# A change to a kernel

A Trainium2 kernel in raw Bass. Each change is traced through the code before it is run; then its result is given, and at the end why.

## The inputs

From the reference program:

~~~python
D_MODEL = 1024
BATCH = 1
SEQ = 1024
DEPTH = 1
HEAD_DIM = 64
CONV_WIDTH = D_MODEL // 2
CONV_K = 3
N_Q_HEADS = (D_MODEL // 2) // HEAD_DIM
N_KV_HEADS = 2
Q_PER_KV = N_Q_HEADS // N_KV_HEADS
ATTN_WIDTH = N_Q_HEADS * HEAD_DIM
KV_WIDTH = N_KV_HEADS * HEAD_DIM
MIX_WIDTH = CONV_WIDTH + ATTN_WIDTH
IN_WIDTH = 3 * CONV_WIDTH + ATTN_WIDTH + 2 * KV_WIDTH
WINDOW = 128
BLOCK = 128
N_BUCKETS = 32
MAX_DISTANCE = 128
N_EXPERTS = 32
TOP_K = 4
D_FF = D_MODEL
SWIGLU_LIMIT = 7.0
SWIGLU_ALPHA = 1.702
MOE_BLOCK = 128
EPS = 1e-5
kernel_name = "hymba_conv_swa_sink_t5_moe_block"
_drawn_inputs = setup_inputs
def setup_inputs(seed: int = 0) -> dict:
    key = jax.random.key(seed)
    ks = jax.random.split(key, 20)
    f32 = jnp.float32
    nrm = lambda k, shape, s: jax.random.normal(k, shape, f32) * s
    return {
        "x": nrm(ks[0], (BATCH, SEQ, D_MODEL), 1.0),
        "norm_mix": 1.0 + nrm(ks[1], (DEPTH, D_MODEL), 0.02),
        "w_in": nrm(ks[2], (DEPTH, D_MODEL, IN_WIDTH), D_MODEL ** -0.5),
        "b_in": nrm(ks[3], (DEPTH, IN_WIDTH), 0.02),
        "conv_w": nrm(ks[4], (DEPTH, CONV_K, CONV_WIDTH), CONV_K ** -0.5),
        "q_norm": 1.0 + nrm(ks[5], (DEPTH, HEAD_DIM), 0.02),
        "k_norm": 1.0 + nrm(ks[6], (DEPTH, HEAD_DIM), 0.02),
        "sinks": nrm(ks[7], (DEPTH, N_Q_HEADS), 1.0),
        "rel_bias": nrm(ks[8], (N_BUCKETS, N_Q_HEADS), 0.1),
        "out_norm_conv": 1.0 + nrm(ks[9], (DEPTH, CONV_WIDTH), 0.02),
        "out_norm_attn": 1.0 + nrm(ks[10], (DEPTH, ATTN_WIDTH), 0.02),
        "w_out": nrm(ks[11], (DEPTH, MIX_WIDTH, D_MODEL), MIX_WIDTH ** -0.5),
        "b_out": nrm(ks[12], (DEPTH, D_MODEL), 0.02),
        "norm_ffn": 1.0 + nrm(ks[13], (DEPTH, D_MODEL), 0.02),
        "w_router": nrm(ks[14], (DEPTH, D_MODEL, N_EXPERTS), D_MODEL ** -0.5),
        "b_router": nrm(ks[15], (DEPTH, N_EXPERTS), 0.01),
        "w1": nrm(ks[16], (DEPTH, N_EXPERTS, D_MODEL, 2 * D_FF), D_MODEL ** -0.5),
        "b1": nrm(ks[17], (DEPTH, N_EXPERTS, 2 * D_FF), 0.02),
        "w2": nrm(ks[18], (DEPTH, N_EXPERTS, D_FF, D_MODEL), D_FF ** -0.5),
        "b2": nrm(ks[19], (DEPTH, N_EXPERTS, D_MODEL), 0.02),
    }
def setup_inputs(seed=0):
    import zlib
    import numpy as np
    out = dict(_drawn_inputs(seed))
    spreads = {}
    factors = {'sinks': 5.325, 'b1': 6.852, 'b2': 7.921}
    for name, (base, spread) in spreads.items():
        noise = np.random.default_rng([zlib.crc32(name.encode()), seed]).standard_normal(out[name].shape)
        drawn = base * np.exp(spread * noise) if base else spread * noise
        out[name] = __import__('jax').numpy.asarray(drawn.astype(out[name].dtype))
    for name, factor in factors.items():
        out[name] = (out[name] * factor).astype(out[name].dtype)
    return out
~~~

## The kernel

This version passes the check below. Parts that the changes do not touch are left out, as marked.

~~~python
from contextlib import ExitStack
import numpy as np
import concourse.bass as bass
from concourse import mybir
ALU = mybir.AluOpType
ACT = mybir.ActivationFunctionType
F32 = mybir.dt.float32
BF16 = mybir.dt.bfloat16
I32 = mybir.dt.int32
U32 = mybir.dt.uint32
AX_X = mybir.AxisListType.X
P = 128
D = 1024
S = 1024
NB = S // P
KD = D // P
CW = 512
CC = CW // P
HD = 64
NH = 8
HALF = NH // 2
NKV = 2
AW = NH * HD
KVW = NKV * HD
QKV0 = 3 * CW
IN_W = 3 * CW + AW + 2 * KVW
NBUCKET = 32
MAX_DISTANCE = 128
NE = 32
TOP_K = 4
LIMIT = 7.0
ALPHA = 1.702
EPS = 1e-5
MASKED = -1e30
CAP = 256
SIZE_STEP = 8
SIZES = tuple(range(P, 209, SIZE_STEP)) + (CAP,)
PIECES = 12
P1 = 8
LOADS = PIECES // 2
PW = 256
REL_W = 384
C_ID, C_TRI, C_IOTA, C_ONES, C_E, C_PART, C_TOK, C_HOT = 0, 128, 256, 512, 640, 672, 673, 689
C_MASK = C_HOT + REL_W
C_FLIP = C_MASK + REL_W
C_W = C_FLIP + P
def constants():
    c = np.zeros((P, C_W), np.float32)
    p = np.arange(P)
    c[:, C_ID:C_ID + P] = np.eye(P)
    c[:, C_TRI:C_TRI + P] = p[:, None] < p[None, :]
    c[:, C_IOTA:C_IOTA + CAP] = np.arange(CAP)
    c[:, C_ONES:C_ONES + P] = 1.0
    c[:, C_E:C_E + NE] = np.arange(NE)
    c[:, C_PART] = p
    tok = p[:, None] + P * np.arange(NB)[None, :]
    c[:, C_TOK:C_TOK + NB] = tok // 32
    c[:, C_TOK + NB:C_TOK + 2 * NB] = tok % 32
    half = NBUCKET // 2
    rel = 255 - np.arange(REL_W)
    n = np.maximum(rel, 1).astype(np.float32)
    large = half + (np.log(n / half) / np.log(MAX_DISTANCE / half) * (NBUCKET - half)).astype(np.int32)
# ... lines 63 to 68 left out
    def __init__(self, sem, unit=1, credit=0):
        self.sem, self.unit, self.credit = sem, unit, credit
    def of(self, t):
        n = t + (1 + self.credit)
        return n if self.unit == 1 else n * self.unit
class Steps:
    def __init__(self, sem, per):
        self.sem, self.per, self.n = sem, per, 0
    def did(self, ins):
        ins.then_inc(self.sem, 1)
        self.n += 1
    def value(self, t):
        return t * self.per + self.n
# ... lines 82 to 85 left out
def head_of(s):
    return HALF * (s // HALF) + 2 * (s % 2) + s % HALF // 2
def mixer(nc, x_rows, out_rows, h2_rows, rel_rows, norm_mix, w_in, b_in, conv_w, q_norm, k_norm, sinks,
          rel_bias, out_norm_conv, out_norm_attn, w_out, b_out, norm_ffn, w_router, b_router, const,
          cst, picked, gates, before):
    ident = cst[:, C_ID:C_ID + P]
    with ExitStack() as ctx:
        def sb(name, shape, dt=F32):
            return ctx.enter_context(nc.sbuf_tensor(name, shape, dt))
        def ps(name, shape):
            return ctx.enter_context(nc.psum_tensor(name, shape, F32))
        all_sems = []
        def sem(name):
            all_sems.append(ctx.enter_context(nc.semaphore(name)))
            return all_sems[-1]
        credited = []
        def event(name, unit=1, credit=0):
            e = Event(sem(name), unit, credit)
            if credit:
                credited.append(e)
            return e
# ... lines 107 to 162 left out
        def cols(n):
            used[0] += n
            return small[:, used[0] - n:used[0]]
# ... lines 166 to 202 left out
        x_turned = [event("x_turned_a"), event("x_turned_b")]
# ... lines 204 to 281 left out
        def wait(eng, e, t):
            eng.wait_ge(e.sem, e.of(t))
        @block.sync
        def _(sp):
            w_rows = w_in[0].rearrange("(k p) n -> p k n", p=P)
            sp.dma_start(x_in[:], x_rows[0:P, :]).then_inc(x_loaded.sem, 16)
            for dst, src in early:
                sp.dma_start(dst, src).then_inc(early_loaded, 16)
            for i in range(2):
                part = slice(i * KD // 2, (i + 1) * KD // 2)
                sp.dma_start(w_in_sb[:, part, QKV0:IN_W], w_rows[:, part, QKV0:IN_W]).then_inc(qkv_w_loaded[i], 16)
            sp.dma_start(b_qkv_row[:], b_in[0, QKV0:IN_W].partition_broadcast(P)).then_inc(qkv_b_loaded, 16)
            sp.wait_ge(rel_made, 1)
            sp.dma_start(rel_rows, rel_row).then_inc(rel_stored, 16)
            def load_conv_w(c):
                for j in range(3):
                    first = j * CW + c * P
                    sp.dma_start(w_in_sb[:, :, first:first + P], w_rows[:, :, first:first + P]).then_inc(conv_w_loaded[c], 16)
            load_conv_w(0)
            sp.wait_ge(rel_stored, 16)
            slanted = bass.AP(tensor=rel_rows.tensor, offset=0, ap=[[1, P], [REL_W, NH], [1, 2 * P]])
            sp.dma_start(probs[:], slanted).then_inc(bias_loaded, 16)
            for c in range(1, CC):
                load_conv_w(c)
            for dst, src in late:
                sp.dma_start(dst, src).then_inc(late_loaded, 16)
            sp.dma_start(w_out_sb[:], w_out[0].rearrange("(k p) n -> p k n", p=P)).then_inc(out_w_loaded, 16)
            def load_block(n, rows):
                wait(sp, x_normed, n)
                sp.dma_start(x_in[:], rows).then_inc(x_loaded.sem, 16)
            def load_residual(t):
                wait(sp, x1_ready, t - 1)
                sp.dma_start(x_res[:], x_rows[bass.ds(t * P, P), :]).then_inc(res_loaded.sem, 16)
            with sp.Fori(0, NB - 1) as t:
                load_block(t, x_rows[bass.ds((t + 1) * P, P), :])
                load_residual(t)
            load_residual(NB - 1)
# ... lines 319 to 440 left out
            def mean(ss, ms, width):
                return nc.vector.tensor_scalar(ms, ss, 1.0 / width, EPS, ALU.mult, ALU.add)
# ... lines 443 to 496 left out
            def then_wait(t, ins):
                vstep.did(ins)
                dve.wait_ge(vstep.sem, vstep.value(t))
# ... lines 500 to 632 left out
            def turn_x(n, i):
                for k in range(4 * i, 4 * i + 4):
                    last = pe.transpose(ps_c[:, i, (k % 4) * P:(k % 4 + 1) * P], xn[:, k * P:(k + 1) * P], ident)
                last.then_inc(x_turned[i].sem, 1)
# ... lines 637 to 766 left out
                one_block(t, True)
            one_block(NB - 1, False)
def experts(nc, h2_rows, out_rows, w1, b1, w2, b2, cst, picked, gates, before):
    ident = cst[:, C_ID:C_ID + P]
    ones = cst[:, C_ONES:C_ONES + P]
    last_size = len(SIZES) - 1
    second_rows = ((SIZES.index(144), 16), (SIZES.index(192), 64), (last_size, P))
    with ExitStack() as ctx:
        def sb(name, shape, dt=F32):
            return ctx.enter_context(nc.sbuf_tensor(name, shape, dt))
        def ps(name, shape):
            return ctx.enter_context(nc.psum_tensor(name, shape, F32))
        def sem(name):
            return ctx.enter_context(nc.semaphore(name))
        credited = []
        def event(name, unit=1, credit=0):
            e = Event(sem(name), unit, credit)
            if credit:
                credited.append(e)
            return e
        def wait(eng, e, t):
            eng.wait_ge(e.sem, e.of(t))
        w_slot = sb("w_slot", [P, LOADS, KD, 2 * PW])
        b1T = sb("b1T", [P, 2 * P1, NE])
        b2T = sb("b2T", [P, KD, NE])
        b1_cur = sb("b1_cur", [P, 2 * P1])
        b2_cur = sb("b2_cur", [P, KD])
        place = sb("place", [P, NB, NE])
        gate_parts = sb("gate_parts", [P, NB, 3, NE], BF16)
        base_row = sb("base_row", [P, P])
        job_row = sb("job_row", [1, 2 * P], I32)
        jobs = sb("jobs", [1, 2], I32)
        iota_b = sb("iota_b", [P, CAP], BF16)
        place_cur = sb("place_cur", [P, NB])
        token = sb("token", [P, NB])
        match = sb("match", [P, NB, CAP], BF16)
        entry = sb("entry", [P, NB, 5], BF16)
        list_sb = sb("list_sb", [P, 2, 5])
        gate_next = sb("gate_next", [P, 2])
        idx_next = sb("idx_next", [P, 2], I32)
        gate_cur = sb("gate_cur", [P, 2])
        idx_cur = sb("idx_cur", [P, 2], I32)
        x_got = sb("x_got", [P, 2, D])
        xT = sb("xT", [P, KD, CAP])
        glu = sb("glu", [P, 3, CAP])
        lin = sb("lin", [P, 3, CAP])
        sig = sb("sig", [P, 3, CAP])
        act_T = sb("act_T", [P, P1, CAP])
        yT = sb("yT", [P, KD, CAP])
        b2_rows = yT[:].rearrange("p m n -> p (m n)")[:, 0:D]
        y_rows = sb("y_rows", [P, 2, D])
        carrier = sb("carrier", [P, 3])
        counts = sb("counts", [P, NE])
        rank = sb("rank", [P, NB, NE])
        other = sb("other", [P, NB, NE])
        n_jobs = sb("n_jobs", [P, NE])
        over = sb("over", [P, 2, NE])
        last_job = sb("last_job", [P, NE])
# ... lines 825 to 831 left out
        earlier = sb("earlier", [P, P])
        order = sb("order", [P, P])
        ends = sb("ends", [1, len(SIZES)], I32)
        narrow = sb("narrow", [P, 8])
        ps_unit = [ps(f"ps_unit{i}", [P, 2, CAP]) for i in range(3)]
        ps_list = ps("ps_list", [P, 512])
        ps_x = [ps(f"ps_x{i}", [P, 2, CAP]) for i in range(2)]
        ps_y = [ps(f"ps_y{i}", [P, 2, 2, P]) for i in range(2)]
        biases_turned = sem("biases_turned")
        biases_read = sem("biases_read")
        carrier_cleared = sem("carrier_cleared")
        buffers = sem("expert_buffers_cleared")
        counters_copied = sem("counters_copied")
        ranked = sem("ranked")
        fields_ready = sem("fields_ready")
        keys_spread = sem("keys_spread")
        order_ready = sem("order_ready")
        fields_spread = sem("fields_spread")
        table_ready = sem("table_ready")
        rstep = Steps(sem("routing_step"), 0)
        units_cleared = sem("units_cleared")
        place_taken = event("place_taken")
        entry_ready = event("entry_ready")
        matched = event("matched")
        gate_summed = event("gate_summed")
        listed = event("listed")
        list_read = event("list_read")
        idx_ready = event("idx_ready")
        gathered_a = event("gathered_a", 16)
        gathered_b = event("gathered_b", 16)
        x_turned = [event(f"x_rows_turned{i}") for i in range(4)]
        xT_ready = [event(f"xT_ready{i}") for i in range(4)]
        w_loaded = [event(f"w_loaded{i}", 16) for i in range(LOADS)]
        unit_done = [event(f"unit_done{p}", 1, 1) for p in range(PIECES)]
        unit_read = [event(f"unit_read{p}", 1, 1) for p in range(PIECES)]
        b1_ready = event("b1_ready")
        cur_ready = event("cur_ready")
        b2_ready = event("b2_ready")
        glu_ready = [event(f"glu_ready{p}") for p in range(P1)]
        sig_ready = [event(f"sig_ready{p}") for p in range(P1)]
        scaled = [event(f"scaled{p}") for p in range(P1)]
        act_ready = [event(f"act_ready{p}") for p in range(P1)]
        y_turned = [event(f"y_turned{i}") for i in range(4)]
        y_read = [event(f"y_read{i}", 1, 1) for i in range(4)]
        pool_moved = Event(sem("pool_moved"), 32, 1)
        carried = [event(f"carried{i}", 1, 1) for i in range(2)]
        TABLES = 4
        block = ctx.enter_context(nc.Block())
        def job_loop(eng):
            eng.wait_ge(table_ready, TABLES)
            n = eng.value_load(jobs[0:1, 0:1], min_val=1, max_val=NE + S * TOP_K // CAP)
            return eng.Fori(0, n)
        def expert_of(eng, q):
            return eng.value_load(job_row[0:1, bass.ds(q, 1)], min_val=0, max_val=NE - 1)
        def size_at(q):
            return job_row[0:1, bass.ds(q + P, 1)]
        def size_of(eng, q):
            return eng.value_load(size_at(q), min_val=0, max_val=last_size)
        @block.sync
        def _(sp):
            def load_pieces(i, e):
                w, first = (w1, 2 * i * PW) if 2 * i < P1 else (w2, (2 * i - P1) * PW)
                src = w[0, e, :, first:first + 2 * PW].rearrange("o (k p) f -> p (o k) f", p=P)
                sp.dma_start(w_slot[:, i, :, :], src).then_inc(w_loaded[i].sem, 16)
            sp.wait_ge(pool_moved.sem, 32)
            with job_loop(sp) as q:
                e = expert_of(sp, q)
                for i in range(LOADS):
                    wait(sp, unit_done[2 * i + 1], q - 1)
                    load_pieces(i, bass.ds(e, 1))
        @block.gpsimd
        def _(pool):
            pool.dma_start(y_rows[0:NE, :, :].rearrange("e h f -> e (h f)"), b1[0]).then_inc(pool_moved.sem, 16)
            pool.dma_start(b2_rows[0:NE, :], b2[0]).then_inc(pool_moved.sem, 16)
            for e in credited:
                pool.sem_inc(e.sem, e.unit * e.credit)
            nc.gpsimd.memset(carrier[:], 0.0).then_inc(carrier_cleared, 1)
            nc.gpsimd.memset(x_got[:], 0.0).then_inc(buffers, 1)
            pool.wait_ge(carrier_cleared, 1)
            def second_block(size, move):
                (small, a), (middle, b), (_, c) = second_rows
                with pool.If(size > small):
                    with pool.If(size > middle):
                        move(c)
                    with pool.Else():
                        move(b)
                with pool.Else():
                    move(a)
            def carry_wait(q, i):
                wait(pool, carried[i], q - 1)
                nc.gpsimd.tensor_tensor(carrier[:, i:i + 1], carrier[:, 2:3], carrier[:, 2:3],
                                        ALU.add).then_inc(carried[i].sem, 1)
            def get(done, i, n):
                nc.gpsimd.indirect_dma_start(
                    out=x_got[0:n, i, :], out_offset=None, in_=h2_rows,
                    in_offset=bass.IndirectOffsetOnAxis(ap=idx_next[0:n, i:i + 1], axis=0)).then_inc(done.sem, 16)
            def gather(t):
                get(gathered_a, 0, P)
                second_block(size_of(pool, t), lambda n: get(gathered_b, 1, n))
            def scatter(t):
                def put(i, n):
                    nc.gpsimd.indirect_dma_start(
                        out=out_rows, out_offset=bass.IndirectOffsetOnAxis(ap=idx_cur[0:n, i:i + 1], axis=0),
                        in_=y_rows[0:n, i, :], in_offset=None, compute_op=ALU.add).then_inc(pool_moved.sem, 16)
                put(0, P)
                second_block(size_of(pool, t), lambda n: put(1, n))
            pool.wait_ge(buffers, 1)
            wait(pool, idx_ready, 0)
            get(gathered_a, 0, P)
            get(gathered_b, 1, P)
            with job_loop(pool) as q:
                wait(pool, x_turned[3], q)
                wait(pool, idx_ready, q + 1)
                carry_wait(q, 0)
                gather(q + 1)
                wait(pool, pool_moved, q - 1)
                wait(pool, y_read[3], q)
                carry_wait(q, 1)
                scatter(q)
            pool.wait_ge(gathered_a.sem, 16)
            n = pool.value_load(jobs[0:1, 0:1], min_val=1, max_val=NE + S * TOP_K // CAP)
            wait(pool, pool_moved, n - 1)
        @block.scalar
        def _(act):
            nc.scalar.copy(iota_b[:], cst[:, C_IOTA:C_IOTA + CAP]).then_inc(counters_copied, 1)
            nc.scalar.copy(entry[:, :, 0], cst[:, C_TOK:C_TOK + NB]).then_inc(counters_copied, 1)
            nc.scalar.copy(entry[:, :, 1], cst[:, C_TOK + NB:C_TOK + 2 * NB]).then_inc(counters_copied, 1)
            for bank in (*(u[:].rearrange("p u n -> p (u n)") for u in ps_unit),
                         *(y[:].rearrange("p h u n -> p (h u n)") for y in ps_y)):
                nc.scalar.activation(bank, cst[:, 0:2 * CAP], ACT.Copy, scale=0.0).then_inc(units_cleared, 1)
            act.wait_ge(biases_read, 3)
            with job_loop(act) as q:
                e = expert_of(act, q)
                wait(act, unit_read[PIECES - 1], q - 1)
                nc.scalar.copy(b2_cur[:], b2T[:, :, bass.ds(e, 1)].rearrange("p m o -> p (m o)")).then_inc(b2_ready.sem, 1)
                for p in range(P1):
                    wait(act, glu_ready[p], q)
                    nc.scalar.activation(sig[:, p % 3, :], glu[:, p % 3, :], ACT.Sigmoid,
                                         scale=ALPHA).then_inc(sig_ready[p].sem, 1)
                wait(act, b2_ready, q)
                for p in range(P1, PIECES):
                    wait(act, unit_done[p], q)
                    for u in range(2):
                        m = 2 * (p - P1) + u
                        last = nc.scalar.activation(yT[:, m, :], ps_unit[p % 3][:, u, :], ACT.Identity,
                                                    bias=b2_cur[:, m:m + 1])
                    last.then_inc(unit_read[p].sem, 1)
        @block.vector
        def _(dve):
            v = nc.vector
            def then_wait(ins):
                rstep.did(ins)
                dve.wait_ge(rstep.sem, rstep.n)
            def match_tokens(t, e, base):
                v.tensor_scalar(place_cur[:], place[:, :, e].rearrange("p b o -> p (b o)"),
                                base, None, ALU.subtract).then_inc(place_taken.sem, 1)
                v.tensor_copy(entry[:, :, 2:5], gate_parts[:, :, :, e].rearrange("p b g o -> p b (g o)"))
                wait(dve, place_taken, t)
                for b in range(NB):
                    last = v.tensor_scalar(match[:, b, :], iota_b[:], place_cur[:, b:b + 1], None, ALU.is_equal)
                last.then_inc(matched.sem, 1)
            def read_list(t):
                wait(dve, listed, t)
                lists = ps_list[:, 0:10].rearrange("p (h f) -> p h f", h=2)
                v.tensor_copy(list_sb[:], lists).then_inc(list_read.sem, 1)
                wait(dve, list_read, t)
                v.scalar_tensor_tensor(out=idx_next[:], in0=list_sb[:, :, 0], scalar=32.0, in1=list_sb[:, :, 1],
                                       op0=ALU.mult, op1=ALU.add).then_inc(idx_ready.sem, 1)
                v.tensor_reduce(gate_next[:], list_sb[:, :, 2:5], AX_X, ALU.add).then_inc(gate_summed.sem, 1)
# ... lines 1001 to 1033 left out
            assert SIZES[:-1] == tuple(SIZES[0] + SIZE_STEP * i for i in range(last_size))
            then_wait(v.tensor_scalar(limits[:, 0, :], cst[:, C_IOTA:C_IOTA + last_size], float(SIZE_STEP), float(SIZES[0]),
                                      ALU.mult, ALU.add))
            then_wait(v.tensor_scalar(limits[:, 1, :], limits[:, 0, :], narrow[:, 4:5], None, ALU.is_lt))
            then_wait(v.tensor_reduce(fields[:, 1:2], limits[:, 1, :], AX_X, ALU.add))
            v.tensor_scalar(narrow[:, 5:6], narrow[:, 0:1], NE - 0.5, 4096.0, ALU.is_gt, ALU.mult)
            then_wait(v.scalar_tensor_tensor(out=narrow[:, 6:7], in0=fields[:, 1:2], scalar=-float(P), in1=job,
                                             op0=ALU.mult, op1=ALU.add))
            then_wait(v.tensor_tensor(order_key[:], narrow[:, 5:6], narrow[:, 6:7], ALU.add))
            then_wait(v.tensor_scalar(reached[:, 0, :], cst[:, C_IOTA:C_IOTA + len(SIZES)], float(P),
                                      float(P * (1 - last_size)), ALU.mult, ALU.add))
            v.tensor_scalar(reached[:, 1, :], reached[:, 0, :], order_key[:], None, ALU.is_gt).then_inc(fields_ready, 1)
            dve.wait_ge(keys_spread, 1)
            then_wait(v.tensor_scalar(earlier[:], ps_list[:, 2 * P:3 * P], order_key[:], None, ALU.is_lt))
            then_wait(v.tensor_reduce(order_rank[:], earlier[:], AX_X, ALU.add))
            v.tensor_copy(ends[:], ps_list[0:1, 3 * P:3 * P + len(SIZES)]).then_inc(table_ready, 1)
            v.tensor_scalar(order[:], cst[:, C_IOTA:C_IOTA + P], order_rank[:], None, ALU.is_equal).then_inc(order_ready, 1)
            dve.wait_ge(fields_spread, 1)
            v.tensor_copy(jobs[0:1, 0:1], last_job[0:1, NE - 1:NE]).then_inc(table_ready, 1)
            v.tensor_copy(job_row[:], ps_list[0:1, P:3 * P]).then_inc(table_ready, 1)
            v.tensor_copy(base_row[:], ps_list[:, 3 * P:4 * P]).then_inc(table_ready, 1)
            dve.wait_ge(table_ready, TABLES)
            match_tokens(0, bass.ds(expert_of(dve, 0), 1), base_row[:, 0:1])
            def read_xT(t, i):
                wait(dve, x_turned[i], t)
                v.tensor_copy(xT[:, 2 * i:2 * i + 2, :], ps_x[i % 2][:]).then_inc(xT_ready[i].sem, 1)
            def clip(q, p):
                wait(dve, unit_done[p], q)
                v.tensor_scalar(glu[:, p % 3, :], ps_unit[p % 3][:, 0, :], b1_cur[:, 2 * p:2 * p + 1], LIMIT,
                                ALU.add, ALU.min).then_inc(glu_ready[p].sem, 1)
                v.tensor_scalar(lin[:, p % 3, :], ps_unit[p % 3][:, 1, :], b1_cur[:, 2 * p + 1:2 * p + 2], LIMIT + 1.0,
                                ALU.add, ALU.min).then_inc(unit_read[p].sem, 1)
            def finish(q, p):
                wait(dve, sig_ready[p], q)
                v.tensor_tensor(sig[:, p % 3, :], sig[:, p % 3, :], glu[:, p % 3, :], ALU.mult).then_inc(scaled[p].sem, 1)
                wait(dve, scaled[p], q)
                v.scalar_tensor_tensor(out=act_T[:, p, :], in0=lin[:, p % 3, :], scalar=1.0 - LIMIT, in1=sig[:, p % 3, :],
                                       op0=ALU.max, op1=ALU.mult).then_inc(act_ready[p].sem, 1)
            def read_y(q, i):
                wait(dve, y_turned[i], q)
                for h in range(2):
                    last = v.tensor_scalar(y_rows[:, h, i * PW:(i + 1) * PW],
                                           ps_y[i % 2][:, h, :, :].rearrange("p u c -> p (u c)"),
                                           gate_cur[:, h:h + 1], None, ALU.mult)
                last.then_inc(y_read[i].sem, 1)
            dve.wait_ge(biases_turned, 1)
            turned = ps_x[0][:].rearrange("p a b -> p (a b)").rearrange("p (j u e) -> p j u e", u=2, e=NE)
            b1_units = b1T[:].rearrange("p (j u) e -> p j u e", u=2)
            v.tensor_copy(b1_units[:, :, 0, :], turned[:, :, 0, :]).then_inc(biases_read, 1)
            v.tensor_scalar(b1_units[:, :, 1, :], turned[:, :, 1, :], 1.0, None, ALU.add).then_inc(biases_read, 1)
            v.tensor_copy(b2T[:], ps_x[1][:].rearrange("p a b -> p (a b)")[:, 0:KD * NE].rearrange(
                "p (m e) -> p m e", e=NE)).then_inc(biases_read, 1)
            read_list(0)
            for i in range(4):
                read_xT(0, i)
            dve.wait_ge(biases_read, 3)
            with job_loop(dve) as q:
                e = expert_of(dve, q)
                e_next = expert_of(dve, q + 1)
                v.tensor_copy(b1_cur[:], b1T[:, :, bass.ds(e, 1)].rearrange("p m o -> p (m o)")).then_inc(b1_ready.sem, 1)
                wait(dve, b1_ready, q)
                for p in range(P1):
                    if p >= 1:
# ... lines 1097 to 1100 left out
                    if p == 3:
                        wait(dve, gate_summed, q)
                        wait(dve, pool_moved, q - 1)
                        v.tensor_copy(idx_cur[:], idx_next[:])
                        v.tensor_copy(gate_cur[:], gate_next[:]).then_inc(cur_ready.sem, 1)
                        wait(dve, cur_ready, q)
                        read_list(q + 1)
                finish(q, P1 - 1)
                for i in range(4):
                    if i >= 1:
                        read_y(q, i - 1)
                    read_xT(q + 1, i)
                read_y(q, 3)
        @block.tensor
        def _(pe):
            def list_tokens(t):
                wait(pe, matched, t)
                for h in range(2):
                    for b in range(NB):
                        last = pe.matmul(ps_list[:, 5 * h:5 * h + 5], match[:, b, h * P:(h + 1) * P], entry[:, b, :],
                                         start=(b == 0), stop=(b == NB - 1))
                last.then_inc(listed.sem, 1)
            def turn_x(t, i):
                if i == 0:
                    wait(pe, gathered_a, t)
                    wait(pe, gathered_b, t)
                if i >= 2:
                    wait(pe, xT_ready[i - 2], t)
                for c in range(2):
                    for h in range(2):
                        k = 2 * i + c
                        last = pe.transpose(ps_x[i % 2][:, c, h * P:(h + 1) * P], x_got[:, h, k * P:(k + 1) * P], ident)
                last.then_inc(x_turned[i].sem, 1)
            def turn_y(q, i, n):
                wait(pe, unit_read[P1 + i], q)
                wait(pe, y_read[(i + 2) % 4], q - 1 if i < 2 else q)
                for u in range(2):
                    for h in range(1 if n <= P else 2):
                        last = pe.transpose(ps_y[i % 2][:, h, u, :], yT[:, 2 * i + u, h * P:(h + 1) * P], ident)
                last.then_inc(y_turned[i].sem, 1)
            def piece(q, p, n):
# ... lines 1142 to 1145 left out
                for u in range(2):
                    for k in range(KD):
# ... lines 1148 to 1155 left out
                        last = pe.matmul(ps_unit[p % 3][:, u, 0:n], w, moving[:, k, 0:n],
                                         start=(k == 0), stop=(k == KD - 1))
                last.then_inc(unit_done[p].sem, 1)
            def run_job(q, n):
                for p in range(PIECES):
# ... lines 1161 to 1166 left out
                    if p > P1:
                        if p == PIECES - 1:
                            turn_x(q + 1, 2)
                        turn_y(q, p - P1 - 1, n)
                turn_x(q + 1, 3)
                turn_y(q, 3, n)
            def run_size(v, lo, hi):
                with pe.If(lo < hi):
                    with pe.Fori(lo, hi) as q:
                        run_job(q, SIZES[v])
            pe.matmul(ps_list[:, 0:NB * NE], cst[:, C_TRI:C_TRI + P], picked[:].rearrange("p b e -> p (b e)"),
                      start=True, stop=False)
            pe.matmul(ps_list[:, 0:NB * NE], ones, before[:, 0:NB, :].rearrange("p b e -> p (b e)"),
                      start=False, stop=True)
            pe.matmul(ps_list[:, NB * NE:NB * NE + NE], ones, before[:, NB, :], start=True, stop=True).then_inc(ranked, 1)
            pe.wait_ge(pool_moved.sem, 32)
            for m in range(2 * P1):
                first = (m // 2) * PW + m % 2
# ... lines 1185 to 1192 left out
            pe.matmul(ps_list[:, 3 * P:3 * P + len(SIZES)], ones, reached[:, 1, :], start=True,
                      stop=True).then_inc(keys_spread, 1)
            pe.wait_ge(order_ready, 1)
            for f in range(3):
# ... lines 1197 to 1199 left out
            list_tokens(0)
            pe.wait_ge(biases_read, 3)
            pe.wait_ge(units_cleared, 5)
            for i in range(4):
                turn_x(0, i)
            pe.wait_ge(table_ready, TABLES)
            most = NE + S * TOP_K // CAP
            at = [0] + [pe.value_load(ends[0:1, i:i + 1], min_val=0, max_val=most) for i in range(len(SIZES))]
            for i in range(len(SIZES)):
                run_size(last_size - i, at[i], at[i + 1])
def program(nc, x, norm_mix, w_in, b_in, conv_w, q_norm, k_norm, sinks, rel_bias, out_norm_conv,
            out_norm_attn, w_out, b_out, norm_ffn, w_router, b_router, w1, b1, w2, b2, const, out):
    x_rows = x.rearrange("o s d -> (o s) d")
    out_rows = out.rearrange("o s d -> (o s) d")
    h2_rows = nc.dram_tensor("h2_rows", (S, D), F32, kind="Internal").ap()
    rel_rows = nc.dram_tensor("rel_rows", (NH, REL_W), F32, kind="Internal").ap()
    with ExitStack() as ctx:
        cst = ctx.enter_context(nc.sbuf_tensor("cst", [P, C_HOT], F32))
        picked = ctx.enter_context(nc.sbuf_tensor("picked", [P, NB, NE], F32))
        gates = ctx.enter_context(nc.sbuf_tensor("gates", [P, NB, NE], F32))
        before = ctx.enter_context(nc.sbuf_tensor("before", [P, NB + 1, NE], F32))
        mixer(nc, x_rows, out_rows, h2_rows, rel_rows, norm_mix, w_in, b_in, conv_w, q_norm, k_norm, sinks,
              rel_bias, out_norm_conv, out_norm_attn, w_out, b_out, norm_ffn, w_router, b_router, const,
              cst, picked, gates, before)
        experts(nc, h2_rows, out_rows, w1, b1, w2, b2, cst, picked, gates, before)
_INS = ["x", "norm_mix", "w_in", "b_in", "conv_w", "q_norm", "k_norm", "sinks", "rel_bias", "out_norm_conv",
        "out_norm_attn", "w_out", "b_out", "norm_ffn", "w_router", "b_router", "w1", "b1", "w2", "b2"]
def kernel(**inputs):
# ... lines 1228 to 1233 left out
    for name in _INS:
        a = _np.ascontiguousarray(inputs[name])
        arrays[f"in_{name}_dram"] = a
        args.append(nc.dram_tensor(f"in_{name}_dram", a.shape, _mybir.dt.from_np(a.dtype), kind="ExternalInput").ap())
    const = constants()
    arrays["const_dram"] = const
    args.append(nc.dram_tensor("const_dram", const.shape, F32, kind="ExternalInput").ap())
    args.append(nc.dram_tensor("out_dram", (1, S, D), F32, kind="ExternalOutput").ap())
# ... lines 1242 to 1245 left out
~~~

## The check

Each version is built for the chip and then run in the instruction-level simulator with its race detector on. The run must end, and the outputs must be finite and agree with the reference within bounds. A version can fail by a data race, a semaphore race, a deadlock, NaN or inf, wrong values, a read of memory that it has not written, or a refusal by the build. The simulator fills memory that was never written with NaN and refuses most reads of bytes that still belong to an earlier tile.

## Change 1, to the kernel above

~~~diff
--- before.py
+++ after.py
@@ -39,8 +39,13 @@
 P1 = 8
 LOADS = PIECES // 2
 PW = 256
+LW = 2 * PW
+W1_LOADS = P1 // 2
+PARTS = 3
+BIAS_W = 3 * D
 REL_W = 384
-C_ID, C_TRI, C_IOTA, C_ONES, C_E, C_PART, C_TOK, C_HOT = 0, 128, 256, 512, 640, 672, 673, 689
+C_ID, C_TRI, C_IOTA, C_ONES, C_E, C_PART, C_TOK, C_HOT = 0, 128, 256, 512, 640, 672, 673, 690
+C_EXPERT = C_HOT - 1
 C_MASK = C_HOT + REL_W
 C_FLIP = C_MASK + REL_W
 C_W = C_FLIP + P
@@ -53,6 +58,7 @@
     c[:, C_ONES:C_ONES + P] = 1.0
     c[:, C_E:C_E + NE] = np.arange(NE)
     c[:, C_PART] = p
+    c[:, C_EXPERT] = p % NE
     tok = p[:, None] + P * np.arange(NB)[None, :]
     c[:, C_TOK:C_TOK + NB] = tok // 32
     c[:, C_TOK + NB:C_TOK + 2 * NB] = tok % 32
@@ -770,6 +776,7 @@
     ident = cst[:, C_ID:C_ID + P]
     ones = cst[:, C_ONES:C_ONES + P]
     last_size = len(SIZES) - 1
+    most_jobs = NE + S * TOP_K // CAP
     second_rows = ((SIZES.index(144), 16), (SIZES.index(192), 64), (last_size, P))
     with ExitStack() as ctx:
         def sb(name, shape, dt=F32):
@@ -791,9 +798,13 @@
         b2T = sb("b2T", [P, KD, NE])
         b1_cur = sb("b1_cur", [P, 2 * P1])
         b2_cur = sb("b2_cur", [P, KD])
+        bias_rows = sb("bias_rows", [PARTS * NE, BIAS_W])
+        bias_parts = sb("bias_parts", [PARTS * NE, BIAS_W], BF16)
+        chosen = sb("chosen", [PARTS * NE, P], BF16)
         place = sb("place", [P, NB, NE])
         gate_parts = sb("gate_parts", [P, NB, 3, NE], BF16)
         base_row = sb("base_row", [P, P])
+        expert_row = sb("expert_row", [P, P])
         job_row = sb("job_row", [1, 2 * P], I32)
         jobs = sb("jobs", [1, 2], I32)
         iota_b = sb("iota_b", [P, CAP], BF16)
@@ -812,6 +823,7 @@
         lin = sb("lin", [P, 3, CAP])
         sig = sb("sig", [P, 3, CAP])
         act_T = sb("act_T", [P, P1, CAP])
+        act_rows = sb("act_rows", [P, 2, PW])
         yT = sb("yT", [P, KD, CAP])
         b2_rows = yT[:].rearrange("p m n -> p (m n)")[:, 0:D]
         y_rows = sb("y_rows", [P, 2, D])
@@ -837,6 +849,10 @@
         ps_list = ps("ps_list", [P, 512])
         ps_x = [ps(f"ps_x{i}", [P, 2, CAP]) for i in range(2)]
         ps_y = [ps(f"ps_y{i}", [P, 2, 2, P]) for i in range(2)]
+        ps_hid = [ps_unit[i][:].rearrange("p u n -> p (u n)") for i in range(2)]
+        ps_act = ps_unit[2][:].rearrange("p c (u n) -> p c u n", u=2)
+        ps_out = [y[:].rearrange("p h u n -> p (h u n)") for y in ps_y]
+        ps_rows = [x[:].rearrange("p c (h n) -> p (c h) n", h=2) for x in ps_x]
         biases_turned = sem("biases_turned")
         biases_read = sem("biases_read")
         carrier_cleared = sem("carrier_cleared")
@@ -850,6 +866,8 @@
         table_ready = sem("table_ready")
         rstep = Steps(sem("routing_step"), 0)
         units_cleared = sem("units_cleared")
+        parts_loaded = sem("bias_parts_loaded")
+        part_made = sem("bias_part_made")
         place_taken = event("place_taken")
         entry_ready = event("entry_ready")
         matched = event("matched")
@@ -873,14 +891,30 @@
         act_ready = [event(f"act_ready{p}") for p in range(P1)]
         y_turned = [event(f"y_turned{i}") for i in range(4)]
         y_read = [event(f"y_read{i}", 1, 1) for i in range(4)]
+        w_used = [unit_done[2 * i + 1] for i in range(LOADS)]
+        chosen_ready = event("chosen_ready")
+        hid_read = [event(f"hid_read{c}", 1, 1) for c in range(W1_LOADS)]
+        out_read = [event(f"out_read{m}", 1, 1) for m in range(2)]
+        min_ready = [event(f"min_ready{c}") for c in range(W1_LOADS)]
+        sigmoid_ready = [event(f"sigmoid_ready{c}") for c in range(W1_LOADS)]
+        gated_ready = [event(f"gated_ready{c}") for c in range(W1_LOADS)]
+        rows_ready = [event(f"rows_ready{c}") for c in range(W1_LOADS)]
+        act_turned = [event(f"act_turned{c}") for c in range(W1_LOADS)]
+        actT_ready = [event(f"actT_ready{c}") for c in range(W1_LOADS)]
         pool_moved = Event(sem("pool_moved"), 32, 1)
+        rows_moved = Event(sem("rows_moved"), 16, 1)
         carried = [event(f"carried{i}", 1, 1) for i in range(2)]
-        TABLES = 4
+        TABLES = 5
         block = ctx.enter_context(nc.Block())
         def job_loop(eng):
             eng.wait_ge(table_ready, TABLES)
-            n = eng.value_load(jobs[0:1, 0:1], min_val=1, max_val=NE + S * TOP_K // CAP)
+            n = eng.value_load(jobs[0:1, 0:1], min_val=1, max_val=most_jobs)
             return eng.Fori(0, n)
+        def job_counts(eng):
+            eng.wait_ge(table_ready, TABLES)
+            wide = eng.value_load(ends[0:1, last_size - 1:last_size], min_val=0, max_val=most_jobs)
+            narrow_jobs = eng.value_load(jobs[0:1, 1:2], min_val=0, max_val=most_jobs)
+            return wide, narrow_jobs
         def expert_of(eng, q):
             return eng.value_load(job_row[0:1, bass.ds(q, 1)], min_val=0, max_val=NE - 1)
         def size_at(q):
@@ -897,7 +931,7 @@
             with job_loop(sp) as q:
                 e = expert_of(sp, q)
                 for i in range(LOADS):
-                    wait(sp, unit_done[2 * i + 1], q - 1)
+                    wait(sp, w_used[i], q - 1)
                     load_pieces(i, bass.ds(e, 1))
         @block.gpsimd
         def _(pool):
@@ -939,18 +973,50 @@
             wait(pool, idx_ready, 0)
             get(gathered_a, 0, P)
             get(gathered_b, 1, P)
-            with job_loop(pool) as q:
-                wait(pool, x_turned[3], q)
-                wait(pool, idx_ready, q + 1)
-                carry_wait(q, 0)
-                gather(q + 1)
-                wait(pool, pool_moved, q - 1)
-                wait(pool, y_read[3], q)
-                carry_wait(q, 1)
-                scatter(q)
+            wait(pool, gathered_a, 0)
+            wait(pool, gathered_b, 0)
+            pool.dma_start(bias_rows[0:NE, 0:2 * D], b1[0]).then_inc(rows_moved.sem, 16)
+            pool.dma_start(bias_rows[0:NE, 2 * D:BIAS_W], b2[0]).then_inc(parts_loaded, 16)
+            for g in range(1, PARTS):
+                pool.dma_start(bias_rows[g * NE:(g + 1) * NE, 0:2 * D], b1[0]).then_inc(parts_loaded, 16)
+                pool.dma_start(bias_rows[g * NE:(g + 1) * NE, 2 * D:BIAS_W], b2[0]).then_inc(parts_loaded, 16)
+            pool.wait_ge(rows_moved.sem, 16)
+            pool.wait_ge(parts_loaded, 16 * (2 * PARTS - 1))
+            for g in range(PARTS):
+                rows = slice(0, (PARTS - g) * NE)
+                if g > 0:
+                    nc.gpsimd.tensor_tensor(bias_rows[rows, :], bias_rows[rows, :], bias_parts[rows, :],
+                                            ALU.subtract).then_inc(part_made, 1)
+                    pool.wait_ge(part_made, 2 * g)
+                nc.gpsimd.tensor_copy(bias_parts[rows, :], bias_rows[rows, :]).then_inc(part_made, 1)
+                pool.wait_ge(part_made, 2 * g + 1)
+            wide, narrow_jobs = job_counts(pool)
+            with pool.If(wide > 0):
+                with pool.Fori(0, wide) as q:
+                    wait(pool, x_turned[3], q)
+                    wait(pool, idx_ready, q + 1)
+                    carry_wait(q, 0)
+                    gather(q + 1)
+                    wait(pool, pool_moved, q - 1)
+                    wait(pool, y_read[3], q)
+                    carry_wait(q, 1)
+                    scatter(q)
+            with pool.If(narrow_jobs > 0):
+                with pool.Fori(0, narrow_jobs) as t:
+                    q = t + wide
+                    wait(pool, x_turned[3], q)
+                    wait(pool, idx_ready, q + 1)
+                    carry_wait(q, 0)
+                    get(gathered_a, 0, P)
+                    wait(pool, rows_moved, t - 1)
+                    wait(pool, out_read[1], t)
+                    carry_wait(q, 1)
+                    nc.gpsimd.indirect_dma_start(
+                        out=out_rows, out_offset=bass.IndirectOffsetOnAxis(ap=idx_cur[:, 0:1], axis=0),
+                        in_=y_rows[:, 0, :], in_offset=None, compute_op=ALU.add).then_inc(rows_moved.sem, 16)
             pool.wait_ge(gathered_a.sem, 16)
-            n = pool.value_load(jobs[0:1, 0:1], min_val=1, max_val=NE + S * TOP_K // CAP)
-            wait(pool, pool_moved, n - 1)
+            wait(pool, pool_moved, wide - 1)
+            wait(pool, rows_moved, narrow_jobs - 1)
         @block.scalar
         def _(act):
             nc.scalar.copy(iota_b[:], cst[:, C_IOTA:C_IOTA + CAP]).then_inc(counters_copied, 1)
@@ -960,7 +1026,7 @@
                          *(y[:].rearrange("p h u n -> p (h u n)") for y in ps_y)):
                 nc.scalar.activation(bank, cst[:, 0:2 * CAP], ACT.Copy, scale=0.0).then_inc(units_cleared, 1)
             act.wait_ge(biases_read, 3)
-            with job_loop(act) as q:
+            def wide_job(q):
                 e = expert_of(act, q)
                 wait(act, unit_read[PIECES - 1], q - 1)
                 nc.scalar.copy(b2_cur[:], b2T[:, :, bass.ds(e, 1)].rearrange("p m o -> p (m o)")).then_inc(b2_ready.sem, 1)
@@ -976,6 +1042,23 @@
                         last = nc.scalar.activation(yT[:, m, :], ps_unit[p % 3][:, u, :], ACT.Identity,
                                                     bias=b2_cur[:, m:m + 1])
                     last.then_inc(unit_read[p].sem, 1)
+            def narrow_job(t, q):
+                for c in range(W1_LOADS):
+                    wait(act, min_ready[c], t)
+                    nc.scalar.activation(sig[:, c % 2, :], glu[:, c % 2, :], ACT.Sigmoid,
+                                         scale=ALPHA).then_inc(sigmoid_ready[c].sem, 1)
+                wait(act, cur_ready, q)
+                for m in range(2):
+                    wait(act, w_used[W1_LOADS + m], q)
+                    nc.scalar.activation(y_rows[:, 0, m * LW:(m + 1) * LW], ps_out[m], ACT.Identity,
+                                         scale=gate_cur[:, 0:1]).then_inc(out_read[m].sem, 1)
+            wide, narrow_jobs = job_counts(act)
+            with act.If(wide > 0):
+                with act.Fori(0, wide) as q:
+                    wide_job(q)
+            with act.If(narrow_jobs > 0):
+                with act.Fori(0, narrow_jobs) as t:
+                    narrow_job(t, t + wide)
         @block.vector
         def _(dve):
             v = nc.vector
@@ -1047,6 +1130,8 @@
             then_wait(v.tensor_scalar(earlier[:], ps_list[:, 2 * P:3 * P], order_key[:], None, ALU.is_lt))
             then_wait(v.tensor_reduce(order_rank[:], earlier[:], AX_X, ALU.add))
             v.tensor_copy(ends[:], ps_list[0:1, 3 * P:3 * P + len(SIZES)]).then_inc(table_ready, 1)
+            v.tensor_tensor(jobs[0:1, 1:2], last_job[0:1, NE - 1:NE],
+                            ps_list[0:1, 3 * P + last_size - 1:3 * P + last_size], ALU.subtract).then_inc(table_ready, 1)
             v.tensor_scalar(order[:], cst[:, C_IOTA:C_IOTA + P], order_rank[:], None, ALU.is_equal).then_inc(order_ready, 1)
             dve.wait_ge(fields_spread, 1)
             v.tensor_copy(jobs[0:1, 0:1], last_job[0:1, NE - 1:NE]).then_inc(table_ready, 1)
@@ -1054,6 +1139,7 @@
             v.tensor_copy(base_row[:], ps_list[:, 3 * P:4 * P]).then_inc(table_ready, 1)
             dve.wait_ge(table_ready, TABLES)
             match_tokens(0, bass.ds(expert_of(dve, 0), 1), base_row[:, 0:1])
+            then_wait(v.tensor_copy(expert_row[:], ps_list[:, P:2 * P]))
             def read_xT(t, i):
                 wait(dve, x_turned[i], t)
                 v.tensor_copy(xT[:, 2 * i:2 * i + 2, :], ps_x[i % 2][:]).then_inc(xT_ready[i].sem, 1)
@@ -1087,7 +1173,7 @@
             for i in range(4):
                 read_xT(0, i)
             dve.wait_ge(biases_read, 3)
-            with job_loop(dve) as q:
+            def wide_job(q):
                 e = expert_of(dve, q)
                 e_next = expert_of(dve, q + 1)
                 v.tensor_copy(b1_cur[:], b1T[:, :, bass.ds(e, 1)].rearrange("p m o -> p (m o)")).then_inc(b1_ready.sem, 1)
@@ -1111,6 +1197,71 @@
                         read_y(q, i - 1)
                     read_xT(q + 1, i)
                 read_y(q, 3)
+            def match_narrow(t, e, base):
+                v.tensor_scalar(place_cur[:], place[:, :, e].rearrange("p b o -> p (b o)"),
+                                base, None, ALU.subtract).then_inc(place_taken.sem, 1)
+                v.tensor_copy(entry[:, :, 2:5], gate_parts[:, :, :, e].rearrange("p b g o -> p b (g o)"))
+                wait(dve, place_taken, t)
+                for b in range(NB):
+                    last = v.tensor_scalar(match[:, b, 0:P], iota_b[:, 0:P], place_cur[:, b:b + 1], None, ALU.is_equal)
+                last.then_inc(matched.sem, 1)
+            def read_narrow_list(t):
+                wait(dve, listed, t)
+                v.tensor_copy(list_sb[:, 0, :], ps_list[:, 0:5]).then_inc(list_read.sem, 1)
+                wait(dve, list_read, t)
+                v.scalar_tensor_tensor(out=idx_next[:, 0:1], in0=list_sb[:, 0, 0:1], scalar=32.0, in1=list_sb[:, 0, 1:2],
+                                       op0=ALU.mult, op1=ALU.add).then_inc(idx_ready.sem, 1)
+                v.tensor_reduce(gate_next[:, 0:1], list_sb[:, 0, 2:5], AX_X, ALU.add).then_inc(gate_summed.sem, 1)
+            def clip_rows(t, q, c):
+                wait(dve, w_used[c], q)
+                pairs = ps_hid[c % 2].rearrange("p (f u) -> p f u", u=2)
+                v.tensor_scalar(glu[:, c % 2, :], pairs[:, :, 0], LIMIT, None, ALU.min).then_inc(min_ready[c].sem, 1)
+                v.tensor_scalar(lin[:, c % 2, :], pairs[:, :, 1], LIMIT, -LIMIT, ALU.min,
+                                ALU.max).then_inc(hid_read[c].sem, 1)
+            def finish_rows(t, c):
+                wait(dve, sigmoid_ready[c], t)
+                v.tensor_tensor(sig[:, c % 2, :], sig[:, c % 2, :], glu[:, c % 2, :],
+                                ALU.mult).then_inc(gated_ready[c].sem, 1)
+                wait(dve, gated_ready[c], t)
+                v.scalar_tensor_tensor(out=act_rows[:, c % 2, :], in0=lin[:, c % 2, :], scalar=1.0, in1=sig[:, c % 2, :],
+                                       op0=ALU.add, op1=ALU.mult).then_inc(rows_ready[c].sem, 1)
+            def read_actT(t, c):
+                wait(dve, act_turned[c], t)
+                v.tensor_copy(act_T[:, 2 * c:2 * c + 2, 0:P], ps_act[:, c % 2, :, :]).then_inc(actT_ready[c].sem, 1)
+            def read_rows(t, i):
+                wait(dve, x_turned[i], t)
+                first = 4 * (i // 2)
+                v.tensor_copy(xT[:, first:first + 4, 0:P], ps_rows[i // 2]).then_inc(xT_ready[i].sem, 1)
+            def narrow_job(t, q):
+                e_next = expert_of(dve, q + 1)
+                wait(dve, w_used[LOADS - 1], q - 1)
+                v.tensor_scalar(chosen[:], cst[0:PARTS * NE, C_EXPERT:C_EXPERT + 1].broadcast_to([PARTS * NE, P]),
+                                expert_row[0:PARTS * NE, bass.ds(q, 1)], None, ALU.is_equal).then_inc(chosen_ready.sem, 1)
+                for c in range(W1_LOADS):
+                    clip_rows(t, q, c)
+                    if c >= 1:
+                        read_actT(t, c - 1)
+                    if c == 0:
+                        match_narrow(q + 1, bass.ds(e_next, 1), base_row[:, bass.ds(q + 1, 1)])
+                    finish_rows(t, c)
+                    if c == 1:
+                        wait(dve, gate_summed, q)
+                        wait(dve, pool_moved, wide - 1)
+                        wait(dve, rows_moved, t - 1)
+                        v.tensor_copy(idx_cur[:, 0:1], idx_next[:, 0:1])
+                        v.tensor_copy(gate_cur[:, 0:1], gate_next[:, 0:1]).then_inc(cur_ready.sem, 1)
+                        wait(dve, cur_ready, q)
+                        read_narrow_list(q + 1)
+                read_actT(t, W1_LOADS - 1)
+                read_rows(q + 1, 1)
+                read_rows(q + 1, 3)
+            wide, narrow_jobs = job_counts(dve)
+            with dve.If(wide > 0):
+                with dve.Fori(0, wide) as q:
+                    wide_job(q)
+            with dve.If(narrow_jobs > 0):
+                with dve.Fori(0, narrow_jobs) as t:
+                    narrow_job(t, t + wide)
         @block.tensor
         def _(pe):
             def list_tokens(t):
@@ -1170,6 +1321,67 @@
                         turn_y(q, p - P1 - 1, n)
                 turn_x(q + 1, 3)
                 turn_y(q, 3, n)
+            def list_rows(t):
+                wait(pe, matched, t)
+                for b in range(NB):
+                    last = pe.matmul(ps_list[:, 0:5], match[:, b, 0:P], entry[:, b, :], start=(b == 0), stop=(b == NB - 1))
+                last.then_inc(listed.sem, 1)
+            def turn_rows(t, i):
+                if i == 1:
+                    wait(pe, gathered_a, t)
+                for c in range(4):
+                    k = 4 * (i // 2) + c
+                    last = pe.transpose(ps_rows[i // 2][:, c, :], x_got[:, 0, k * P:(k + 1) * P], ident)
+                last.then_inc(x_turned[i].sem, 1)
+            def turn_act(t, c):
+                wait(pe, rows_ready[c], t)
+                if c >= 2:
+                    wait(pe, actT_ready[c - 2], t)
+                for u in range(2):
+                    last = pe.transpose(ps_act[:, c % 2, u, :], act_rows[:, c % 2, u * P:(u + 1) * P], ident)
+                last.then_inc(act_turned[c].sem, 1)
+            def first_layer(t, q, c):
+                wait(pe, w_loaded[c], q)
+                wait(pe, hid_read[(c + 2) % W1_LOADS], t - 1 if c < 2 else t)
+                for k in range(KD):
+                    if c == 0 and k % 4 == 0:
+                        wait(pe, xT_ready[2 * (k // 4) + 1], q)
+                    pe.matmul(ps_hid[c % 2], xT[:, k, 0:P], w_slot[:, c, k, :], start=(k == 0), stop=False)
+                if c == 0:
+                    wait(pe, chosen_ready, t)
+                pe.matmul(ps_hid[c % 2], chosen[:], bias_parts[:, c * LW:(c + 1) * LW],
+                          start=False, stop=True).then_inc(w_used[c].sem, 1)
+            def second_layer(t, q, m, ks):
+                for k in ks:
+                    if k == 0:
+                        wait(pe, w_loaded[W1_LOADS + m], q)
+                        wait(pe, out_read[m], t - 1)
+                    if m == 0 and k % 2 == 0:
+                        wait(pe, actT_ready[k // 2], t)
+                    pe.matmul(ps_out[m], act_T[:, k, 0:P], w_slot[:, W1_LOADS + m, k, :], start=(k == 0), stop=False)
+            def add_out_bias(q, m):
+                first = 2 * D + m * LW
+                pe.matmul(ps_out[m], chosen[:], bias_parts[:, first:first + LW],
+                          start=False, stop=True).then_inc(w_used[W1_LOADS + m].sem, 1)
+            def narrow_job(t, q):
+                wait(pe, y_read[2], wide - 1)
+                wait(pe, y_read[3], wide - 1)
+                first_layer(t, q, 0)
+                first_layer(t, q, 1)
+                list_rows(q + 1)
+                turn_act(t, 0)
+                first_layer(t, q, 2)
+                turn_act(t, 1)
+                first_layer(t, q, 3)
+                turn_act(t, 2)
+                second_layer(t, q, 0, range(0, 6))
+                turn_act(t, 3)
+                turn_rows(q + 1, 1)
+                turn_rows(q + 1, 3)
+                second_layer(t, q, 1, range(0, 6))
+                for m in range(2):
+                    second_layer(t, q, m, range(6, KD))
+                    add_out_bias(q, m)
             def run_size(v, lo, hi):
                 with pe.If(lo < hi):
                     with pe.Fori(lo, hi) as q:
@@ -1203,10 +1415,14 @@
             for i in range(4):
                 turn_x(0, i)
             pe.wait_ge(table_ready, TABLES)
-            most = NE + S * TOP_K // CAP
-            at = [0] + [pe.value_load(ends[0:1, i:i + 1], min_val=0, max_val=most) for i in range(len(SIZES))]
-            for i in range(len(SIZES)):
+            wide, narrow_jobs = job_counts(pe)
+            at = [0] + [pe.value_load(ends[0:1, i:i + 1], min_val=0, max_val=most_jobs) for i in range(last_size)]
+            for i in range(last_size):
                 run_size(last_size - i, at[i], at[i + 1])
+            pe.wait_ge(part_made, 2 * PARTS - 1)
+            with pe.If(narrow_jobs > 0):
+                with pe.Fori(0, narrow_jobs) as t:
+                    narrow_job(t, t + wide)
 def program(nc, x, norm_mix, w_in, b_in, conv_w, q_norm, k_norm, sinks, rel_bias, out_norm_conv,
             out_norm_attn, w_out, b_out, norm_ffn, w_router, b_router, w1, b1, w2, b2, const, out):
     x_rows = x.rearrange("o s d -> (o s) d")
~~~

### Trace

1. Hunks in order.
- Constants: `C_HOT` becomes 690 and column 689 becomes `C_EXPERT`, holding `p % NE`.
- New SBUF: `bias_rows` [96, 3072] F32, `bias_parts` BF16, `chosen`, `expert_row`, `act_rows`.
- New PSUM views: `ps_hid` on `ps_unit[0..1]`, `ps_act` on `ps_unit[2]`, `ps_out` on `ps_y`, `ps_rows` on `ps_x`.
- New events; `TABLES` becomes 5; `job_counts` loads `wide` and `narrow_jobs`.
- Sync waits on `w_used[i]`, an alias of `unit_done[2*i+1]`.
- Pool builds bias parts, then runs a wide and a narrow loop.
- ACT, DVE and PE likewise split into wide and narrow loops. DVE adds a `jobs[0:1, 1:2]` write and an `expert_row` copy from `ps_list`.
- PE runs only sizes above 128 in `run_size`, then the narrow loop.

2. Constants. `C_TOK + 2*NB` is 673+16 = 689, so column 689 is free, and the mask offsets derive from `C_HOT`. The column lies inside `cst`, shaped [P, C_HOT]. The loading lines are left out.

3. Space. Added per partition: 12288 + 6144 + 256 + 512 + 2048 = 21248 B. The printed experts tensors come to roughly 164 KB (`w_slot` 98304; five tensors of 8192; glu/lin/sig 9216; the rest small), plus about 6 KB outer. That makes about 192 KB against about 208 KiB usable, a margin well above 5 KiB. No PSUM is added.

4. Table count. Increments of `table_ready`: `ends`, `jobs[1]`, `jobs[0]`, `job_row`, `base_row`: five. Is `ps_list[.., 3P+last_size-1]` still valid when subtracted? PE rewrites that region only after `order_ready`, which is incremented by a later DVE instruction. `ends[last_size-1]` counts jobs of size index at least 1, since `reached` tests the key against 128*(i+1-last_size). The remaining jobs hold at most 128 tokens, so the narrow half is sufficient.

5. Bias parts. `parts_loaded` gets 1+2+2 = 5 DMAs = 80 = `16 * (2 * PARTS - 1)`. `part_made` goes 1, 2, 3, 4, 5 with a wait after each, and PE waits for 5. Rows 64..95 end as the high part, 32..63 as the next remainder, 0..31 as the last. `chosen` selects `p % 32 == expert` in all three, so the sum restores the bias. The bias DMAs write fresh tensors, and Pool touches SBUF only.

6. `expert_row`. Its source must be the spread expert field. `job_row` copies `ps_list[0:1, P:3P]` and its first P entries are experts, so the contents match. Now the order:
`match_tokens(0, bass.ds(expert_of(dve, 0), 1), base_row[:, 0:1])`
`then_wait(v.tensor_copy(expert_row[:], ps_list[:, P:2 * P]))`
The first ends with `last.then_inc(matched.sem, 1)`. So `matched` can reach 1 before the copy is complete. PE, after the `f` loop, runs `list_tokens(0)`, whose only printed wait is `wait(pe, matched, t)`, value 1. It then writes `ps_list[:, 0:5]` and `[:, 5:10]` on 128 partitions.

7. Can these overlap in a harmful way? `ps_list` is [P, 512] F32, 2048 B: exactly one bank. DVE reads columns 128..255 and PE writes 0..9, disjoint bytes but the same bank in all four quadrants. The Trainium skill's PSUM page says two engines on one bank and quadrant at once raise `PSUM_COLLISION`, even at disjoint columns, and that the hardware neither arbitrates nor stalls.
Does anything else order them? The copy increments `routing_step`, which only DVE awaits. PE's later waits (`biases_read`, `units_cleared`, `table_ready`) stand after `list_tokens(0)`, and lines 1197-1199 belong to the field spread, before `matched` can be met. Before this change the last DVE read of the bank was `base_row`, closed by `dve.wait_ge(table_ready, TABLES)` ahead of the match. The new read is therefore unordered against the PE writes: a bank conflict at startup, on every input.

8. Does the narrow loop share banks unsafely elsewhere? `ps_act` halves share one bank. `turn_act(1)` waits `rows_ready[1]`, and DVE issues `read_actT(0)` before `finish_rows(1)`, so the read precedes it. For c=0 of the following job, `rows_ready[0]` comes after `read_actT(3)`. `ps_hid[c%2]` waits `hid_read[(c+2)%4]`: at t=0, c=0 the value is 1, met by the credit; c=2 needs `hid_read[0]` at 2. In these places the whole bank is guarded.

9. Transition from wide to narrow. `ps_out` is the old `ps_y`; PE waits `y_read[2]` and `y_read[3]` at `wide-1`, value wide+1 including the credit. `ps_unit` banks 0..2 were read by ACT, and the last `turn_y` calls wait `unit_read[8..11]`. `ps_x` reuse is covered by `xT_ready[1]` and `xT_ready[3]` at q; the [0] and [2] copies are earlier on the FIFO DVE.

10. Counters. `unit_done[odd]` is bumped once per job in both modes; `w_used[5]` at q-1 is q+1, guarding `chosen` and `act_T`. `pool_moved` at `wide-1` is 32*(wide+1): the initial 32 plus wide scatters. `rows_moved` at t-1 is 16*(t+1): the b1 load plus t scatters. With t=0 it is 16, already met.

11. First narrow scatter against the last wide scatter on `out_rows`: Pool waits `out_read[1]` at t. ACT produces it after `cur_ready`, which DVE bumps after `pool_moved` at `wide-1`. Ordered. The same chain guards `y_rows`, `idx_cur` and `gate_cur`.

12. `idx_next` overwritten while a gather reads it? `read_narrow_list(q+1)` follows `listed`, which follows `first_layer(q, 0)`, which needs `xT_ready` at q and so `gathered_a` for q. Closed. `act_rows` reuse: `read_actT(c-2)` has awaited `act_turned[c-2]` before `finish_rows(c)`.

13. Values. Pairs (f u) match interleaved columns; the clamp gives min 7 for glu and [-7, 7] for lin, then (lin+1)*sig*glu. The wide form stores b1+1 and clamps at 8 and -6, the same result. `act_T` slice k = 2c+u meets w2 rows k*128+p. No fault found.

14. Deadlock? In narrow job order, PE's `turn_act(0)` needs `rows_ready[0]`, which DVE produces after `clip_rows(0)` and the match; `list_rows` comes before it and needs only `matched`. DVE's `read_narrow_list` waits `listed`, issued before `turn_act(0)`. No cycle.

15. Weighing. The narrow path is closely guarded. The single fault is step 7: DVE's `expert_row` read of the `ps_list` bank after `matched` has released PE into that bank. It occurs at startup, independent of routing. The doubt is whether disjoint columns of one bank are reported; by the stated bank rule they should be. The forecast is a data race of the PSUM-bank kind.

Verdict before the run: it fails with a data race (chance of passing: 25 in 100).

### Result

The version failed with a data race.

~~~text
PsumBankConflict: PSUM bank conflict (core 0): PE WRITE(ps_list) and the earlier DVE READ(ps_list) both use PSUM bank 3, partitions 0-31, and nothing orders them: the earlier instruction is DVE instruction #607 and engine PE is only synchronized with DVE instructions through #606.
Prior Instruction I-1855 : DVE TensorCopy out=[dt.float32@expert_row_set:[[128, 128], [1, 128]]] in=[dt.float32@ps_list_set+128:[[512, 128], [1, 128]]]  update:S[routing_step]++1
Current Instruction I-2203 :  PE Matmult wait:S[matched]>=1 out=[dt.float32@ps_list_set:[[512, 128], [1, 5]]] in=[dt.bfloat16@entry_set:[[40, 128], [1, 5]], dt.bfloat16@match_set:[[2048, 128], [1, 128]]] start_tensor_calc=True stop_tensor_calc=False tile_size=(128, 128) tile_position=(0, 0) 
~~~

## Trying a fix

Steps 6 and 7 found it. DVE #607, I-1855, is the `expert_row` copy; I-2203 is `list_tokens(0)`. Waiting for `matched` synchronizes PE only through #606, and both use bank 3. The copy must finish before the match sequence that signals `matched`.

~~~diff
--- before.py
+++ after.py
@@ -1139,6 +1139,6 @@
             v.tensor_copy(base_row[:], ps_list[:, 3 * P:4 * P]).then_inc(table_ready, 1)
             dve.wait_ge(table_ready, TABLES)
+            then_wait(v.tensor_copy(expert_row[:], ps_list[:, P:2 * P]))
             match_tokens(0, bass.ds(expert_of(dve, 0), 1), base_row[:, 0:1])
-            then_wait(v.tensor_copy(expert_row[:], ps_list[:, P:2 * P]))
             def read_xT(t, i):
                 wait(dve, x_turned[i], t)
~~~

The copy still follows `fields_spread`, and DVE now waits for its completion before the instructions that lead to `matched`; PE therefore cannot write `ps_list` during it. Counts and space stay the same, and no new wait cycle appears. The narrow path was never reached by the failed run, so a hidden race, a wrong value or a left-out constant load remains the risk. The printed waits there appear complete, which favours a pass. Chance of passing: 85 in 100.

The patched version passed the check.

The run confirms that finishing the copy before the match sequence removes the conflict, and that the narrow path passes on this input; the patched version was not run on a chip. The patch cures the fault by order and keeps every part of the change. It gives up the overlap of the copy with `list_tokens(0)`, which the bank rule forbids anyway, and it also holds the match sequence until the copy is complete. The rule asks for less than the try says: it is enough that the copy is complete when `matched` is incremented; it need not be complete before the match sequence begins. The printed lines show no other place to mend.

## Why change 1 failed

The deciding rule is on the Trainium skill's PSUM page: two engines in one bank and quadrant at once collide, even at disjoint columns. A chip whose accesses overlap in time raises `PSUM_COLLISION` and mostly gets wrong data (not run). Before the change, `dve.wait_ge(table_ready, TABLES)` stood between the `base_row` copy, DVE's last read of the bank ahead of the first match, and the match that released PE.

The trace in hindsight. Step 7 decided it, and steps 5, 9 and 10 hold on a recount: 80 for `parts_loaded`, five `part_made` increments, `pool_moved` at 32*(wide+1), `rows_moved` at 16*(t+1).

Step 2 leaves the loading of `cst` to unseen lines. Step 7 assumes that the left-out lines of the `f` loop hold no later wait, which the message confirms. Step 9 leans partly on `run_job`, printed in part.

The result settles step 15's doubt whether disjoint columns of one bank are reported. The patched version keeps the narrow path unchanged, so the simulator objects to nothing else there on this input; the chip is not run.

To carry over. When a change adds a read of a PSUM bank, take each access of that bank by another engine. Check that the read is complete before the semaphore increment that releases that access, or that the read stands behind a wait on that access's completion. Compare banks and quadrants, since disjoint columns do not separate two engines.
